# A change to a kernel

A Trainium2 kernel in raw Bass. Each change is traced through the code before it is run; then its result is given, and at the end why.

## The inputs

From the reference program:

~~~python
D_MODEL = 1024
BATCH = 1
SEQ = 128
DEPTH = 2
DEC_BATCH = 1
DEC_SEQ = 512
PAST_LEN = 128
GRID_W = 64
MIX_WIDTH = D_MODEL
CONV_CH = D_MODEL // 4
HYENA_CH = D_MODEL // 4
FOURIER_CH = D_MODEL // 4
HEAD_DIM = 64
N_Q_HEADS = (D_MODEL // 4) // HEAD_DIM
N_KV_HEADS = N_Q_HEADS // 2
Q_PER_KV = N_Q_HEADS // N_KV_HEADS
ATT_CH = N_Q_HEADS * HEAD_DIM
IN_COLS = 2 * CONV_CH + 3 * HYENA_CH + FOURIER_CH + (N_Q_HEADS + 2 * N_KV_HEADS) * HEAD_DIM
CONV_WIDTH = 31
SHORT_WIDTH = 3
HYENA_ORDER = 2
HYENA_EMB = 33
HYENA_FFN = 64
HYENA_DECAY_TARGET = 1e-2
HYENA_FAST_PCT = 0.3
HYENA_SLOW_PCT = 1.5
HYENA_SHIFT = 0.05
WINDOW = 128
ATT_BLOCK = 128
ROPE_BASE = 10000.0
N_GROUPS = 4
EXPERTS_PER_GROUP = 8
N_EXPERTS = N_GROUPS * EXPERTS_PER_GROUP
TOP_K = 2
D_EXPERT = 256
MOE_BLOCK = 256
N_MOD = 6
EPS = 1e-6
NEG_INF = -1e30
kernel_name = "hybrid_prefix_diffusion_trunk_step"
~~~

The reference program's inputs, by name, type and shape:

~~~text
x_prompt: float32 [1, 128, 1024]
x_sample: float32 [1, 512, 1024]
cache_k: float32 [1, 2, 128, 2, 64]
cache_v: float32 [1, 2, 128, 2, 64]
c: float32 [1, 1024]
c_ctx: float32 [1024]
ada_w: float32 [2, 1024, 6144]
ada_b: float32 [2, 6144]
norm1_g: float32 [2, 1024]
norm2_g: float32 [2, 1024]
w_in: float32 [2, 1024, 2048]
conv_dw_w: float32 [2, 31, 256]
conv_dw_b: float32 [2, 256]
conv_ln_g: float32 [2, 256]
conv_ln_b: float32 [2, 256]
hy_short_w: float32 [2, 3, 768]
hy_short_b: float32 [2, 768]
hy_fw1: float32 [2, 33, 64]
hy_fb1: float32 [2, 64]
hy_freq1: float32 [2, 64]
hy_fw2: float32 [2, 64, 64]
hy_fb2: float32 [2, 64]
hy_freq2: float32 [2, 64]
hy_fw3: float32 [2, 64, 1024]
hy_fb3: float32 [2, 1024]
hy_d: float32 [2, 2, 256]
attn_sink: float32 [2, 4]
w_out: float32 [2, 1024, 1024]
router_coarse_w: float32 [2, 1024, 4]
router_coarse_b: float32 [2, 4]
router_fine_w: float32 [2, 1024, 32]
router_fine_b: float32 [2, 32]
exp_gate: float32 [2, 32, 1024, 256]
exp_up: float32 [2, 32, 1024, 256]
exp_down: float32 [2, 32, 256, 1024]
norm_f_g: float32 [1024]
~~~

## The kernel

This version passes the check below. Parts that the changes do not touch are left out, as marked.

~~~python
import numpy as np
import concourse.bass as bass
from concourse import mybir
from contextlib import ExitStack
F32 = mybir.dt.float32
I32 = mybir.dt.int32
U32 = mybir.dt.uint32
ALU = mybir.AluOpType
ACT = mybir.ActivationFunctionType
AX = mybir.AxisListType
P = 128
D = 1024
KC = D // P
LS, LP = 512, 128
T = LS + LP
NT = T // P
DEPTH = 2
CH = 256
# ... lines 19 to 21 left out
FFN = 64
EMB = 33
HD = 64
NG, EPG, NE, FE = 4, 8, 32, 256
TOPK = 2
# ... lines 27 to 41 left out
def constants():
    c = {}
# ... lines 44 to 58 stand in the diff
    fr = np.linspace(1e-4, nb - 1, nb)
    lo, hi = np.log(1e-2) / 1.5, np.log(1e-2) / 0.3
    for L in (LS, LP):
# ... lines 62 to 68 stand in the diff
    inv = 10000.0 ** (-np.arange(16) / 16)
    ang = np.concatenate([(tok // GRID_W)[:, None] * inv, (tok % GRID_W)[:, None] * inv], axis=1)
    c["rope"] = f(np.stack([np.tile(np.cos(ang).T, (4, 1)), np.tile(np.sin(ang).T, (4, 1))], axis=1))
# ... lines 72 to 85 left out
def trunk(nc, io, out):
    ctx = ExitStack()
    with ctx:
        def sem(name):
            return ctx.enter_context(nc.semaphore(name))
        def sb(name, shape, dt=F32):
            return ctx.enter_context(nc.sbuf_tensor(name, shape, dt))
        xT = sb("xT", [P, KC, T])
# ... lines 94 to 105 stand in the diff
        sq = sb("sq", [P, 8, P])
        ident, ones, mean_d, mean_c, rot, tri, mask_l, mask_r = [sq[:, i, :] for i in range(8)]
        iota = sb("iota", [P, P + NT * TOPK + 1])
# ... lines 109 to 120 left out
        fw1 = sb("fw1", [EMB, FFN])
        fw2 = sb("fw2", [FFN, FFN])
        fw3_ = sb("fw3", [P, 2 * 2 * CH])
        fw3 = fw3_[0:FFN + 1, :].rearrange("p (a b c) -> p a b c", a=2, b=2)
# ... lines 125 to 131 left out
        WORK = 8192
        work = sb("work", [P, WORK])
        def at(base, off, *dims):
            n = int(np.prod(dims))
# ... lines 136 to 142 stand in the diff
        yflat = yT[:, :, :].rearrange("p k t -> p (k t)")
# ... lines 144 to 150 left out
        acc = at(work, CW + 2 * GW, 2, CONV)
# ... lines 152 to 158 stand in the diff
        qrope = at(work, 0, 2, LS)
# ... lines 160 to 166 left out
        zs = at(work, 3840, NT, CH)
        ctmp = at(work, 5120, 2, 2, 2, CH)
        h1 = at(work, 2 * T, T)
        h2 = at(work, 3 * T, T)
        fa_ = at(work, 4 * T, T)
        fk_ = at(work, 5 * T, T)
        ftime = at(work, 6 * T, 2, 2, CH)
        fabs = at(work, 6 * T + 1024, 2, 2, CH)
        fsum = at(work, 6 * T + 2048, 2, 2, CH)
# ... lines 176 to 181 stand in the diff
        xg = at(work, 0, SLOTS, HALF)
# ... lines 183 to 204 left out
        top = [rt(NT) for _ in range(2)]
# ... lines 206 to 208 left out
        before = rt(NT + 1, NE)
        lgT = at(work, 7 * D, T)
        ediff = rt(NT)
        emx = rt(NT)
# ... lines 213 to 239 left out
        ps = ctx.enter_context(nc.psum_tensor("ps", [P, 8, 512], F32))
# ... lines 241 to 245 left out
        const_in = sem("const_in")
# ... lines 247 to 258 left out
        fpar_in = sem("fpar_in")
# ... lines 260 to 267 stand in the diff
        par_mm = sem("par_mm")
        par_ev = sem("par_ev")
        mods_ok = sem("mods_ok")
        dchain = sem("dchain")
# ... lines 272 to 294 left out
        fo_x = sem("fo_x")
# ... lines 296 to 301 stand in the diff
        at_ev = sem("at_ev")
# ... lines 303 to 310 left out
        at_pv = sem("at_pv")
# ... lines 312 to 323 stand in the diff
        hy_f = sem("hy_f")
        hy_raw = sem("hy_raw")
        hy_abs = sem("hy_abs")
        hy_eo = sem("hy_eo")
# ... lines 328 to 333 stand in the diff
        k_in = sem("k_in")
        hy_zt = sem("hy_zt")
# ... lines 336 to 341 stand in the diff
        wo_mm = sem("wo_mm")
# ... lines 343 to 350 left out
        ro_sub = sem("ro_sub")
# ... lines 352 to 359 stand in the diff
        ro_tok = sem("ro_tok")
# ... lines 361 to 418 left out
        I_CONV, I_FOUR, I_ATT, I_HY, I_OUT = 8, 9, 10, 11, 12
        def wait_item(eng, i):
            eng.wait_ge(w_full[i % SLOTS], 16 * (i // SLOTS))
        def slot(i, *dims):
            return at(ring[:, i % SLOTS, :], 0, *dims)
        GRP = ((0, LS), (LS, T))
# ... lines 425 to 430 stand in the diff
            eng.sem_clear(go[name])
        block = ctx.enter_context(nc.Block())
        @block.sync
        def _(sp):
# ... lines 435 to 440 left out
            def table(dst, name):
                full = dst[:, :] if len(dst.shape) == 2 else dst[:, :, :]
                sp.dma_start(full, io["c_" + name]).then_inc(const_in, 16)
            ada_first(0, 0)
# ... lines 445 to 453 stand in the diff
# ... lines 454 to 458 left out
# ... lines 459 to 471 stand in the diff
                        sp.wait_ge(k_out, 32)
# ... lines 473 to 479 stand in the diff
                    for q, name in ((0, "exp_gate"), (1, "exp_up")):
                        src = io[name].rearrange("l e (p k) f -> (l e) p (k f)", k=KC)
                        sp.dma_start(gw[:, q, :], src[l * NE + e]).then_inc(wg_full[s], 16)
                def expert_down(s, e):
                    gw = slot(s, 3, KC * FE)
                    src = io["exp_down"].rearrange("l e (p k) f -> (l e) p (k f)", k=2)
                    sp.dma_start(gw[:, 2, :], src[l * NE + e]).then_inc(wd_full[s], 16)
# ... lines 487 to 518 left out
            for t in range(NT):
                sp.wait_ge(hs_ev, 2 * t + 2)
                dst = out["y_sample"][0, t * P:(t + 1) * P, :] if t < 4 else out["y_prompt"][0]
# ... lines 522 to 526 left out
        def _(pool):
# ... lines 528 to 532 left out
            def parameters(l):
# ... lines 534 to 544 left out
                for dst, src in (
# ... lines 546 to 560 left out
                    pool.dma_start(dst, src).then_inc(par_in, 16)
# ... lines 562 to 571 left out
            with pool.Fori(0, DEPTH) as l:
                for o in range(2):
# ... lines 574 to 584 left out
                    for g in range(2):
# ... lines 586 to 594 stand in the diff
# ... lines 595 to 643 left out
        def _(pe):
# ... lines 645 to 662 left out
            with pe.Fori(0, DEPTH) as l:
                def ada(k):
# ... lines 665 to 669 left out
                    for b in range(3):
                        for g in range(4):
                            col = D * g + 512 * b if b < 2 else 4 * D + 512 * g
# ... lines 673 to 675 left out
                def filter_rows(o):
                    for t in range(NT):
# ... lines 678 to 695 stand in the diff
                    last.then_inc(hy_k, 1)
# ... lines 697 to 704 left out
# ... lines 705 to 731 stand in the diff
                nc.tensor.transpose(ps[:, 3, 144:272], ckv[:, 0, :], ident).then_inc(par_mm, 1)
# ... lines 733 to 755 left out
                wait_item(pe, I_FOUR)
                w = slot(I_FOUR, KC, CH)
# ... lines 758 to 789 stand in the diff
                                     ps[:, m, :], ps[:, 2 + m, 0:LP])
# ... lines 791 to 802 left out
                for m in range(3):
# ... lines 804 to 810 stand in the diff
# ... lines 811 to 821 left out
                pe.wait_ge(at_ev, 8)
# ... lines 823 to 835 left out
                def score(i, h):
# ... lines 837 to 839 left out
                    if i < 4:
                        lo, hi = max(i - 1, 0), min(i + 2, 4)
# ... lines 842 to 851 left out
                for i in range(NT):
                    lo, hi = max(i - 1, 0), min(i + 2, 4)
# ... lines 854 to 881 left out
                    for q in range(2):
                        last = nc.tensor.transpose(ps[:, 5, q * P:(q + 1) * P], otok[:, q * P:(q + 1) * P], ident)
# ... lines 884 to 917 stand in the diff
# ... lines 918 to 1020 left out
        def _(act):
            A = nc.scalar.activation
            def squares(ready, step_, base, sq_sem):
                for k in range(KC):
                    act.wait_ge(ready, base + step_ * k)
                    A(hT[:, k, :], xT[:, k, :], ACT.Square).then_inc(sq_sem, 1)
            def root(ms_sem, rt_sem):
                act.wait_ge(ms_sem, 1)
                A(rms[:, 0:LS], ps[:, 0, :], ACT.Sqrt, bias=epsc[:, :]).then_inc(rt_sem, 1)
                A(rms[:, LS:T], ps[:, 1, 0:LP], ACT.Sqrt, bias=epsc[:, :]).then_inc(rt_sem, 1)
# ... lines 1031 to 1035 left out
            for t in range(NT):
                act.wait_ge(xT_mm, t + 1)
                for q in range(2):
                    A(xT[:, 4 * q:4 * q + 4, t * P:(t + 1) * P],
                      ps[:, 4 * (t % 2) + q, :].rearrange("p (k t) -> p k t", k=4), ACT.Copy).then_inc(xT_in, 1)
# ... lines 1041 to 1045 left out
            act.wait_ge(xT_in, 2 * NT)
# ... lines 1047 to 1056 stand in the diff
                        act.wait_ge(hy_eo, n + 1)
# ... lines 1058 to 1073 stand in the diff
                act.wait_ge(mods_ok, 3)
                modulate(0, xn0, h0)
                for c in range(2):
                    act.wait_ge(cv_mm, 2 * c + 1)
                    for (a, b), bank in ((GRP[0], 2 + c), (GRP[1], 6 + c)):
                        last = A(sig[:, c, a:b], ps[:, bank, 0:b - a], ACT.Sigmoid)
                    last.then_inc(cv_sig, 1)
# ... lines 1081 to 1099 stand in the diff
                        for h in range(2):
                            last = A(qraw[m * HD:(m + 1) * HD, h, a:b], ps[h * HD:(h + 1) * HD, bank, 0:b - a], ACT.Copy)
                        last.then_inc(at_ev, 1)
                act.wait_ge(at_mm, 3)
                A(kraw[:, 0:LS], ps[:, 4, :], ACT.Copy).then_inc(at_ev, 1)
                A(kraw[:, LS:T], ps[:, 5, 0:LP], ACT.Copy).then_inc(at_ev, 1)
                act.wait_ge(at_mm, 4)
                A(vtok[:, 0:4, :], ps[:, 6, :].rearrange("p (t c) -> p t c", t=4), ACT.Copy).then_inc(at_ev, 1)
# ... lines 1108 to 1113 stand in the diff
                act.wait_ge(hy_u, 1)
# ... lines 1115 to 1118 left out
# ... lines 1119 to 1124 stand in the diff
                        A(yT[:, c, a:b], acc[:, c, a + o:b + o], ACT.Silu, scale=prmT[:, c, R_LNG:R_LNG + 1],
# ... lines 1126 to 1141 left out
                for i in range(NT):
                    nk = (3, 4, 4, 3, 1)[i]
                    for h in range(4):
# ... lines 1145 to 1147 left out
                        A(probT[:, h, 0:nk * P], ps[:, 4 + h % 2, 0:nk * P], ACT.Copy).then_inc(at_te, 1)
# ... lines 1149 to 1154 left out
                for o in range(2):
                    for c in range(2):
# ... lines 1157 to 1162 stand in the diff
                act.wait_ge(ro_sub, 1)
                A(gexp[:, :, :], gt[:, :, :], ACT.Exp).then_inc(ro_exp, 1)
                for t in range(NT):
                    act.wait_ge(hs_mm, t + 1)
                    if t >= 2:
# ... lines 1168 to 1175 stand in the diff
                turns = act.value_load(nturn[0:1, 0:1], min_val=NE // SLOTS, max_val=NBLK // SLOTS)
                for q in range(2):
                    act.wait_ge(hs_st[q], 16 * ((NT + 1 - q) // 2))
                def rows_out(s):
                    A(xe[:, s, :, :], ps[:, s, :].rearrange("p (k t) -> p k t", k=4), ACT.Copy).then_inc(xe_ok[s], 1)
                act.wait_ge(xt_mm[0], 1)
                rows_out(0)
                with act.Fori(0, turns) as j:
                    for s in range(SLOTS):
# ... lines 1185 to 1190 left out
                        A(ye[:, s, :], ps[:, 6 + s, :], ACT.Copy).then_inc(ye_a[s], 1)
                for s in range(SLOTS):
                    act.wait_ge(y_out[s], turns * 16 + 16)
                for t in range(NT):
# ... lines 1195 to 1197 left out
                    A(ysum[:, t % 2, :], ycomb[:, t % 2, 0, :], ACT.Copy, scale=wgt[0][:, t:t + 1]).then_inc(yc_first, 1)
# ... lines 1199 to 1210 left out
        def _(dve):
            V = nc.vector
            chain = [0]
            def step(ins):
                chain[0] += 1
                ins.then_inc(dchain, 1)
                dve.wait_ge(dchain, chain[0])
# ... lines 1218 to 1221 left out
            def add_square(k, sq_sem, ss_sem):
# ... lines 1223 to 1225 left out
                V.tensor_tensor(hT[:, 0, :], hT[:, 0, :], hT[:, k, :], ALU.add).then_inc(ss_sem, 1)
            def normalise(rt_sem, xn_sem):
                dve.wait_ge(rt_sem, 2)
                step(V.reciprocal(rinv[:, :], rms[:, :]))
                for k in range(KC):
                    V.tensor_tensor(hT[:, k, :], xT[:, k, :], rinv[:, :], ALU.mult).then_inc(xn_sem, 1)
# ... lines 1232 to 1239 left out
            with dve.Fori(0, DEPTH):
# ... lines 1241 to 1243 left out
                def sine_argument(done):
# ... lines 1245 to 1249 left out
                    V.tensor_scalar(a, a, 3.1415925, -3.1415925, ALU.min, ALU.max).then_inc(done, 1)
# ... lines 1251 to 1258 stand in the diff
                    step(last)
                    sine_argument(done)
                for o in range(2):
                    for t in range(NT):
# ... lines 1263 to 1269 stand in the diff
                        V.tensor_tensor(f, ps[:, t % 2, :].rearrange("p (q c) -> p q c", q=2), row(win[:, t, :], 2),
# ... lines 1271 to 1273 left out
                        if t in (0, 4):
                            step(V.tensor_tensor(evod[:, t, 0, :], f[:, 0, :], f[:, 1, :], ALU.add))
                            step(V.tensor_copy(f[0:1, 0, :], evod[0:1, t, 0, :]))
# ... lines 1277 to 1282 stand in the diff
                    step(V.tensor_scalar(rnorm[:, o, :], ps[:, 1, 0:4], EPS, None, ALU.add))
                    V.reciprocal(rnorm[:, o, :], rnorm[:, o, :]).then_inc(hy_rn, 1)
# ... lines 1285 to 1288 left out
                def add_bias(part, p0, p1, bank, r):
                    src = ps[p0:p1, bank:bank + 2, :].rearrange("p b (q r) -> p (b q) r", r=P)[:, :, r:r + 2]
                    bias = ada_b[p0:p1, part, :].rearrange("p (k a) -> p k a", a=1).to_broadcast([p1 - p0, KC, 2])
                    V.tensor_tensor(mods[p0:p1, part, :, :], src, bias, ALU.add).then_inc(mods_ok, 1)
# ... lines 1293 to 1332 left out
                for m in range(3):
                    src, dst = (qraw[:, m, 0:LS], qrope[:, m, :]) if m < 2 else (kraw[:, 0:LS], krope[:, :])
# ... lines 1335 to 1371 left out
                def maximum(i):
# ... lines 1373 to 1383 left out
                    V.tensor_tensor(ast[:, i % 2, 2, :], sink, ast[:, i % 2, 5, :], ALU.subtract).then_inc(at_max, 1)
# ... lines 1385 to 1392 left out
                for o in range(2):
                    for c in range(2):
                        dve.wait_ge(hy_zt, 2 * o + c + 1)
# ... lines 1396 to 1417 stand in the diff
                    if m >= 2:
                        add_square(m - 1, sq1, ss1)
                    dve.wait_ge(wo_mm, m + 1)
                    for g, (a, b) in enumerate(GRP):
                        bank = m % 4 + 4 * g
# ... lines 1423 to 1430 left out
                V.tensor_copy(lgT[0:36, LS:T], ps[0:36, 3, 0:LP]).then_inc(ro_lt, 1)
# ... lines 1432 to 1436 left out
                V.tensor_tensor(gt[:, :, :], lc, bc(gmax[:, :], NG), ALU.subtract).then_inc(ro_sub, 1)
# ... lines 1438 to 1459 left out
                step(V.tensor_tensor(before[:, 2, :], both[:, 0, :], both[:, 1, :], ALU.add))
# ... lines 1461 to 1467 stand in the diff
                step(V.tensor_copy(cnt[:, :], ps[:, 3, NT * NE:(NT + 1) * NE]))
# ... lines 1469 to 1503 left out
                V.tensor_tensor(ohb[:, :, :], ohb[:, :, :], bc(iota[:, P:P + 2 * NT], NBLK + SLOTS), ALU.mult).then_inc(ro_1h, 1)
# ... lines 1505 to 1511 left out
                V.tensor_tensor(tabs[:, :, :], tabi[:, :, :], halfi[:, 0:1].rearrange("p (a b) -> p a b", b=1)
# ... lines 1513 to 1519 stand in the diff
# ... lines 1520 to 1544 left out
def program(nc, arrays):
    io = {}
    for name, a in arrays.items():
        io[name] = nc.dram_tensor("in_" + name, a.shape, mybir.dt.from_np(a.dtype), kind="ExternalInput").ap()
# ... lines 1549 to 1559 left out
~~~

## The check

Each version is built for the chip and then run in the instruction-level simulator with its race detector on. The run must end, and the outputs must be finite and agree with the reference within bounds. A version can fail by a data race, a semaphore race, a deadlock, NaN or inf, wrong values, a read of memory that it has not written, or a refusal by the build. The simulator fills memory that was never written with NaN and refuses most reads of bytes that still belong to an earlier tile.

## Change 1, to the kernel above

~~~diff
--- before.py
+++ after.py
@@ -44,15 +44,21 @@
     f = lambda a: np.ascontiguousarray(a, dtype=np.float32)
     def tile_rows(a):
         return a.reshape(-1, P, a.shape[-1]).transpose(1, 0, 2)
-    for n, L in (("s", LS), ("p", LP)):
-        t = np.arange(L, dtype=np.float64)
-        w = 2 * np.pi * np.outer(t, np.arange(L) + 0.5) / (2 * L)
-        c["fwd_" + n] = f(tile_rows(np.concatenate([np.cos(w), -np.sin(w)], axis=1)))
-        c["inv_" + n] = f(tile_rows(np.concatenate([np.cos(w.T), -np.sin(w.T)], axis=0) / L))
-        g = 2 * np.pi * (np.outer(t, t) % L) / L
-        c["mix_" + n] = f(tile_rows(np.concatenate([np.cos(g), np.sin(g)], axis=1) / np.sqrt(L * CH)))
-    t = np.arange(CH, dtype=np.float64)
-    g = 2 * np.pi * (np.outer(t, t) % CH) / CH
+    t = np.arange(LP, dtype=np.float64)
+    w = 2 * np.pi * np.outer(t, t + 0.5) / (2 * LP)
+    c["fwd_p"] = f(tile_rows(np.concatenate([np.cos(w), -np.sin(w)], axis=1)))
+    c["inv_p"] = f(tile_rows(np.concatenate([np.cos(w.T), -np.sin(w.T)], axis=0) / LP))
+    g = 2 * np.pi * (np.outer(t, t) % LP) / LP
+    c["mix_p"] = f(tile_rows(np.concatenate([np.cos(g), np.sin(g)], axis=1) / np.sqrt(LP * CH)))
+    split = np.arange(LS).reshape(-1, 2).T.reshape(-1)
+    half = np.arange(LS // 2)
+    w = 2 * np.pi * np.outer(split, half + 0.5) / (2 * LS)
+    c["fwd_s"] = f(tile_rows(np.concatenate([np.cos(w), -np.sin(w)], axis=1)))
+    w = w.T.reshape(2, P, LS)
+    c["inv_s"] = f(np.stack([np.cos(w), -np.sin(w)], axis=1).reshape(4, P, LS).transpose(1, 0, 2) / LS)
+    g = 2 * np.pi * (np.outer(split, half) % LS) / LS
+    c["mix_s"] = f(tile_rows(np.concatenate([np.cos(g), np.sin(g)], axis=1) / np.sqrt(LS * CH)))
+    g = 2 * np.pi * (np.outer(np.arange(CH).reshape(-1, 2).T.reshape(-1), np.arange(P)) % CH) / CH
     c["mix_c"] = f(tile_rows(np.concatenate([np.cos(g), -np.sin(g)], axis=1)))
     feat, win = [], []
     nb = (EMB - 1) // 2
@@ -62,7 +68,8 @@
         t = np.linspace(0.0, 1.0, L)[:, None]
         w = 2 * np.pi * np.arange(L)[:, None] / L
         feat.append(np.concatenate([t, np.cos(fr * w), -np.sin(fr * w)], axis=1))
-        win.append(np.exp(-t * np.abs(np.linspace(lo, hi, CH))[None]) + 0.05)
+        rows = np.exp(-t * np.abs(np.linspace(lo, hi, CH))[None]) + 0.05
+        win.append(rows[split] if L == LS else rows)
     c["feat"] = f(np.concatenate(feat).T)
     c["win"] = f(tile_rows(np.concatenate(win)))
     tok = np.arange(LS)
@@ -94,12 +101,13 @@
         hT = sb("hT", [P, KC, T])
         yT = sb("yT", [P, KC, T])
         ring = sb("ring", [P, SLOTS, WSLOT])
-        dft = sb("dft", [P, 4, 2 * LS])
-        inv_s = sb("inv_s", [P, 8, LS])
+        fwd_s = sb("fwd_s", [P, 4, LS])
+        inv_s = sb("inv_s", [P, 4, LS])
+        mix_s = sb("mix_s", [P, 4, LS])
         fwd_p = sb("fwd_p", [P, 1, 2 * LP])
         inv_p = sb("inv_p", [P, 2, LP])
         mix_p = sb("mix_p", [P, 1, 2 * LP])
-        mix_c = sb("mix_c", [P, 2, 2 * CH])
+        mix_c = sb("mix_c", [P, 2, CH])
         feat = sb("feat", [EMB, T])
         win = sb("win", [P, NT, CH])
         rope = sb("rope", [P, 2, LS])
@@ -136,7 +144,7 @@
             v = base[:, off:off + n]
             if len(dims) == 1:
                 return v
-            names = "abcd"[:len(dims)]
+            names = "abcde"[:len(dims)]
             return v.rearrange("p (" + " ".join(names) + ") -> p " + " ".join(names),
                                **{x: d for x, d in zip(names[1:], dims[1:])})
         hflat = hT[:, :, :].rearrange("p k t -> p (k t)")
@@ -152,7 +160,6 @@
         crs = at(work, CW + 2 * GW + 2 * CONV, CONV)
         crn = at(work, CW + 2 * GW + 3 * CONV, CONV)
         fX = at(work, WORK - 3840, NT, CH)
-        fA = at(work, WORK - 2560, 2, 2, T)
         qraw = at(work, WORK - 2560, 2, T)
         kraw = at(work, WORK - 1280, T)
         vtok = at(work, WORK - 640, NT, P)
@@ -176,6 +183,12 @@
         adarow = at(work, 2 * T, 2 * D)
         kspec = at(hflat, 0, 2, NT, CH)
         yspec = at(hflat, 2560, 2, NT, CH)
+        feo = at(yflat, 0, 2, 2, 2, CH)
+        fA = at(yflat, 2560, 2, 2, T)
+        fm = at(yflat, 0, 2, T)
+        ek = at(work, 6912, 2, 2, CH)
+        ez = at(work, 7168, 2, 2, CH)
+        zpm = at(work, 0, 2, 2, 2, CH)
         evod = at(yflat, 0, NT, 2, CH)
         knew = at(yflat, 2560, 2, NT, CH)
         rnorm = sb("rnorm", [P, 2, 4])
@@ -260,8 +273,6 @@
         w_full0 = sem("w_full0")
         w_full1 = sem("w_full1")
         w_used = sem("w_used")
-        cs_in = sem("cs_in")
-        f_in = sem("f_in")
         row_mm = sem("row_mm")
         row_ev = sem("row_ev")
         ada_t = sem("ada_t")
@@ -296,6 +307,8 @@
         fo_xe = sem("fo_xe")
         fo_a = sem("fo_a")
         fo_ae = sem("fo_ae")
+        fo_ac = sem("fo_ac")
+        fo_be = sem("fo_be")
         fo_b = sem("fo_b")
         yc_ok = sem("yc_ok")
         at_mm = sem("at_mm")
@@ -312,12 +325,9 @@
         at_o = sem("at_o")
         at_ot = sem("at_ot")
         yd_ok = sem("yd_ok")
-        hy_m1 = sem("hy_m1")
-        hy_a1 = sem("hy_a1")
-        hy_s1 = sem("hy_s1")
-        hy_m2 = sem("hy_m2")
-        hy_a2 = sem("hy_a2")
-        hy_s2 = sem("hy_s2")
+        hy_lay = sem("hy_lay")
+        hy_phase = sem("hy_phase")
+        hy_sine = sem("hy_sine")
         hy_u = sem("hy_u")
         hy_u1 = sem("hy_u1")
         hy_uc = sem("hy_uc")
@@ -328,6 +338,8 @@
         hy_norm = sem("hy_norm")
         hy_rn = sem("hy_rn")
         hy_k = sem("hy_k")
+        hy_es = sem("hy_es")
+        hy_kd = sem("hy_kd")
         hy_ke = sem("hy_ke")
         hy_sum = sem("hy_sum")
         k_out = sem("k_out")
@@ -336,6 +348,9 @@
         hy_z = sem("hy_z")
         hy_dz = sem("hy_dz")
         hy_fz = sem("hy_fz")
+        hy_ez = sem("hy_ez")
+        hy_y0 = sem("hy_y0")
+        hy_yp = sem("hy_yp")
         hy_y = sem("hy_y")
         hy_inv = sem("hy_inv")
         hy_zn = sem("hy_zn")
@@ -352,8 +367,6 @@
         ro_exp = sem("ro_exp")
         ro_oh = sem("ro_oh")
         ro_rank = sem("ro_rank")
-        ro_sub2 = sem("ro_sub2")
-        ro_exp2 = sem("ro_exp2")
         ro_tab = sem("ro_tab")
         ro_1h = sem("ro_1h")
         ro_tm = sem("ro_tm")
@@ -425,6 +438,8 @@
         def tap(m, j):
             r = R_SW + 3 * j + m // 2
             return prmT[:, m % 2, r:r + 1]
+        def of_tile(t):
+            return slice(t // 2 + 256 * (t % 2), 256 * (t % 2) + 256, 2) if t < 4 else slice(LS, T)
         def last_of_layer(eng, name):
             eng.drain().then_inc(arrived, 1)
             eng.wait_ge(go[name], 1)
@@ -445,9 +460,8 @@
             table(feat, "feat")
             table(win, "win")
             ada_first(0, 1)
-            table(dft, "fwd_s")
-            for dst, name in ((fwd_p, "fwd_p"), (inv_p, "inv_p"), (mix_p, "mix_p"), (mix_c, "mix_c"), (iota, "iota"),
-                              (rope, "rope")):
+            for dst, name in ((fwd_s, "fwd_s"), (fwd_p, "fwd_p"), (inv_p, "inv_p"), (mix_p, "mix_p"), (mix_c, "mix_c"),
+                              (iota, "iota"), (rope, "rope"), (mix_s, "mix_s"), (inv_s, "inv_s")):
                 table(dst, name)
             with sp.Fori(0, DEPTH) as l:
                 ada = io["ada_w"][l].rearrange("(p k) n -> p k n", k=KC)
@@ -459,13 +473,7 @@
                 for i, lo, n, used, count in ((I_CONV, 0, 512, w_used, KC - 1), (I_FOUR, 1280, 256, w_used, KC),
                                               (I_ATT, 1536, 512, cv_mm, 4), (I_HY, 512, 768, fo_x, NT)):
                     sp.wait_ge(used, count)
-                    if i == I_FOUR:
-                        sp.wait_ge(hy_k, 6)
-                        sp.dma_start(dft[:, :, :], io["c_mix_s"]).then_inc(cs_in, 16)
                     sp.dma_start(slot(i, KC, n), win_l[:, :, lo:lo + n]).then_inc(w_full[i % SLOTS], 16)
-                sp.wait_ge(fo_a, 6)
-                sp.dma_start(dft[:, :, :], io["c_fwd_s"]).then_inc(f_in, 16)
-                sp.dma_start(inv_s[:, :, :], io["c_inv_s"]).then_inc(f_in, 16)
                 for i, used, count in ((I_OUT, at_mm, 5), (I_OUT + 1, hy_u, 7)):
                     sp.wait_ge(used, count)
                     if used is hy_u:
@@ -473,7 +481,8 @@
                         sp.dma_start(kspec.rearrange("p q t c -> p (q t c)"), K_dram[0]).then_inc(k_in, 16)
                     h = i - I_OUT
                     sp.dma_start(slot(i, 4, D), wout_l[:, 4 * h:4 * h + 4, :]).then_inc(w_full[i % SLOTS], 16)
-                sp.wait_ge(hy_y, 5)
+                sp.wait_ge(hy_y0, 1)
+                sp.wait_ge(hy_y, 1)
                 sp.dma_start(kspec.rearrange("p q t c -> p (q t c)"), K_dram[1]).then_inc(k_in, 16)
                 def expert(s, e):
                     gw = slot(s, 3, KC * FE)
@@ -586,9 +595,24 @@
                         pool.tensor_tensor(fsum[:, g, 0, :], fsum[:, g, 0, :], fsum[:, g, 1, :], ALU.add).then_inc(hy_sum, 1)
                 pool.wait_ge(mods_ok, 3)
                 modulate_context(0, xn0, hc0)
+                pool.wait_ge(k_out, 32)
+                for c in range(2):
+                    pool.wait_ge(fo_ae, 2 * c + 2)
+                    pool.tensor_tensor(fA[:, c, :, 0:CH], feo[:, c, 0, :, :], feo[:, c, 1, :, :], ALU.add).then_inc(fo_ac, 1)
+                    pool.tensor_tensor(fA[:, c, :, CH:LS], feo[:, c, 0, :, :], feo[:, c, 1, :, :], ALU.subtract) \
+                        .then_inc(fo_ac, 1)
                 pool.wait_ge(at_ev, 8)
                 for q, name in ((0, "state_k"), (1, "state_v")):
                     pool.dma_start(out[name][0, l].rearrange("t h d -> t (h d)"), kvo[:, q, :]).then_inc(kv_out, 16)
+                pool.wait_ge(fo_b, 2)
+                pool.wait_ge(fo_be, 2)
+                pool.tensor_tensor(yT[:, 4, :], fm[:, 0, :], fm[:, 1, :], ALU.add).then_inc(yc_ok, 1)
+                pool.tensor_tensor(yT[:, 5, :], fm[:, 0, :], fm[:, 1, :], ALU.subtract).then_inc(yc_ok, 1)
+                for o in range(2):
+                    pool.wait_ge(hy_yp, o + 1)
+                    pool.tensor_tensor(yspec[:, :, 0, :], zpm[:, 0, 0, :, :], zpm[:, 0, 1, :, :], ALU.add)
+                    pool.tensor_tensor(yspec[:, :, 2, :], zpm[:, 0, 0, :, :], zpm[:, 0, 1, :, :], ALU.subtract) \
+                        .then_inc(hy_y0, 1)
                 modulate_context(1, xn1, hc1)
                 for s in range(SLOTS):
                     pool.dma_start(xg[:, s, :], io["x_prompt"][0][:, 0:HALF]).then_inc(y_out[s], 16)
@@ -678,18 +702,19 @@
                         n = NT * o + t
                         if t >= 2:
                             pe.wait_ge(hy_raw, n - 1)
-                        mm(ps[:, t % 2, :], h2[0:FFN + 1, t * P:(t + 1) * P], fw3[:, :, o, :],
+                        mm(ps[:, t % 2, :], h2[0:FFN + 1, of_tile(t)], fw3[:, :, o, :],
                            start=True, stop=True).then_inc(hy_f, 1)
                 def filter_spectrum(o):
                     pe.wait_ge(hy_eo, NT * (o + 1))
-                    for q in range(2):
-                        for f in range(4):
-                            for t in range(4):
-                                last = mm(ps[:, 2 * q + f // 2, (f % 2) * CH:(f % 2 + 1) * CH],
-                                          dft[:, t, q * LS + f * P:q * LS + (f + 1) * P], evod[:, t, q, :],
-                                          start=(t == 0), stop=(t == 3))
+                    for f in range(2):
+                        for e in range(2):
+                            for q in range(2):
+                                for t in range(2):
+                                    last = mm(ps[:, 2 * f + e, q * CH:(q + 1) * CH],
+                                              fwd_s[:, 2 * e + t, q * CH + f * P:q * CH + (f + 1) * P],
+                                              evod[:, 2 * e + t, q, :], start=(t == 0), stop=(t == 1))
                         last.then_inc(hy_k, 1)
-                    pe.wait_ge(hy_ke, 4 * o + 1)
+                    pe.wait_ge(hy_kd, 2 * o + 1)
                     for q in range(2):
                         last = mm(ps[:, 0, q * CH:(q + 1) * CH], fwd_p[:, 0, q * LP:(q + 1) * LP], evod[:, 4, q, :],
                                   start=True, stop=True)
@@ -705,27 +730,28 @@
                 pe.wait_ge(fpar_in, l * (16 * 8) + 16 * 8)
                 mean_square(ss0, ms0)
                 pe.wait_ge(rt0, 2)
-                pe.wait_ge(const_in, 16 * 9)
+                pe.wait_ge(const_in, 16 * 11)
                 nc.tensor.transpose(ps[0:FFN, 2, 0:4], frow[:, :], ident[0:4, 0:4]).then_inc(row_mm, 1)
                 mm(ps[0:FFN, 0, :], fw1[:, :], feat[:, 0:LS], start=True, stop=True)
-                mm(ps[0:FFN, 1, 0:LP], fw1[:, :], feat[:, LS:T], start=True, stop=True).then_inc(hy_m1, 1)
+                mm(ps[0:FFN, 1, 0:LP], fw1[:, :], feat[:, LS:T], start=True, stop=True).then_inc(hy_lay, 1)
                 ada(2)
-                pe.wait_ge(hy_s1, 1)
+                pe.wait_ge(hy_sine, 1)
                 mm(ps[0:FFN, 0, :], fw2[:, :], h1[0:FFN, 0:LS], start=True, stop=True)
-                mm(ps[0:FFN, 1, 0:LP], fw2[:, :], h1[0:FFN, LS:T], start=True, stop=True).then_inc(hy_m2, 1)
+                mm(ps[0:FFN, 1, 0:LP], fw2[:, :], h1[0:FFN, LS:T], start=True, stop=True).then_inc(hy_lay, 1)
                 ada(3)
-                pe.wait_ge(hy_s2, 1)
+                pe.wait_ge(hy_sine, 2)
                 filter_rows(0)
                 ada(4)
                 filter_spectrum(0)
                 ada(5)
-                pe.wait_ge(hy_ke, 4)
+                pe.wait_ge(hy_ke, 1)
                 pe.wait_ge(hy_rn, 1)
                 filter_rows(1)
                 ada(6)
                 pe.wait_ge(par_in, l * (16 * 17) + 16 * 17)
                 filter_spectrum(1)
-                pe.wait_ge(hy_ke, 8)
+                pe.wait_ge(hy_kd, 4)
+                pe.wait_ge(hy_ke, 2)
                 for c in range(2):
                     nc.tensor.transpose(ps[:, 3, c * ROWS:(c + 1) * ROWS], prm[:, c * P:(c + 1) * P], ident[0:ROWS, 0:ROWS])
                 mm(ps[:, 3, 104:144], ones[0:1, :], brow[:, :], start=True, stop=True)
@@ -758,32 +784,20 @@
                 pe.wait_ge(cv_glu, 2)
                 for t in range(NT):
                     for k in range(KC):
-                        last = mm(ps[:, t, 0:CH], hT[:, k, t * P:(t + 1) * P], w[:, k, :], start=(k == 0), stop=(k == KC - 1))
+                        last = mm(ps[:, t, 0:CH], hT[:, k, of_tile(t)], w[:, k, :], start=(k == 0), stop=(k == KC - 1))
                     last.then_inc(fo_x, 1)
-                pe.wait_ge(cs_in, 16)
                 pe.wait_ge(fo_xe, 5)
                 for c in range(2):
-                    for q in range(2):
-                        for t in range(4):
-                            last = mm(ps[:, (5 + 2 * c + q) % 8, :], fX[:, t, c * P:(c + 1) * P],
-                                      dft[:, t, q * LS:(q + 1) * LS], start=(t == 0), stop=(t == 3))
+                    for e in range(2):
+                        for t in range(2):
+                            last = mm(ps[:, (5 + 2 * c + e) % 8, :], fX[:, 2 * e + t, c:CH:2], mix_s[:, 2 * e + t, :],
+                                      start=(t == 0), stop=(t == 1))
                         last.then_inc(fo_a, 1)
                 for c in range(2):
-                    mm(ps[:, 1 + c, 0:CH], fX[:, 4, c * P:(c + 1) * P], mix_p[:, 0, :], start=True, stop=True) \
-                        .then_inc(fo_a, 1)
-                pe.wait_ge(fo_ae, 6)
-                for m in range(2):
-                    n = 0
-                    for c in range(2):
-                        for q in range(2):
-                            lhs = mix_c[:, c, q * CH + m * P:q * CH + (m + 1) * P]
-                            mm(ps[:, 3 + m, :], lhs, fA[:, c, q, 0:LS], start=(n == 0), stop=(n == 3))
-                            last = mm(ps[:, 5 + m, 0:LP], lhs, fA[:, c, q, LS:T], start=(n == 0), stop=(n == 3))
-                            n += 1
-                    last.then_inc(fo_b, 1)
+                    mm(ps[:, 1 + c, 0:CH], fX[:, 4, c:CH:2], mix_p[:, 0, :], start=True, stop=True).then_inc(fo_a, 1)
                 wait_item(pe, I_ATT)
                 w = slot(I_ATT, KC, 512)
-                pe.wait_ge(yc_ok, 4)
+                pe.wait_ge(fo_ae, 6)
                 for m in range(2):
                     for k in range(KC):
                         last = group(k, KC, lambda k: w[:, k, m * P:(m + 1) * P],
@@ -804,7 +818,16 @@
                     pe.wait_ge(at_ev, 4 if m < 2 else 6)
                     src = qraw[:, m, 0:LS] if m < 2 else kraw[:, 0:LS]
                     mm(ps[:, m, :], rot, src, start=True, stop=True).then_inc(at_rot, 1)
+                pe.wait_ge(fo_ac, 4)
+                pe.wait_ge(at_ev, 8)
+                for c in range(2):
+                    for q in range(2):
+                        lhs = mix_c[:, c, q * P:(q + 1) * P]
+                        mm(ps[:, 3 + c, :], lhs, fA[:, c, q, 0:LS], start=(q == 0), stop=(q == 1))
+                        last = mm(ps[:, 5 + c, 0:LP], lhs, fA[:, c, q, LS:T], start=(q == 0), stop=(q == 1))
+                    last.then_inc(fo_b, 1)
                 pe.wait_ge(cv_tap, 2 * TAPS)
+                pe.wait_ge(fo_be, 2)
                 for c in range(2):
                     mm(ps[:, 5, :], mean_c, acc[:, c, 0:LS], start=(c == 0), stop=(c == 1))
                     last = mm(ps[:, 4, 0:CONV - LS], mean_c, acc[:, c, LS:CONV], start=(c == 0), stop=(c == 1))
@@ -884,34 +907,38 @@
                     last.then_inc(at_ot, 1)
                 pe.wait_ge(yd_ok, NT)
                 pe.wait_ge(hy_uc, 6)
-                pe.wait_ge(f_in, 32)
                 for o in range(2):
                     for c in range(2):
                         if o:
                             pe.wait_ge(hy_zn, c + 1)
                         for t in range(NT):
                             bank, col = (c, t * P) if t < 4 else (2 + c, 0)
-                            last = nc.tensor.transpose(ps[:, bank, col:col + P], u[c][:, t * P:(t + 1) * P], ident)
+                            last = nc.tensor.transpose(ps[:, bank, col:col + P], u[c][:, of_tile(t)], ident)
                         last.then_inc(hy_zt, 1)
                     pe.wait_ge(hy_z, 2 * (o + 1))
                     for q in range(2):
                         last = mm(ps[:, 4, q * CH:(q + 1) * CH], fwd_p[:, 0, q * LP:(q + 1) * LP], zs[:, 4, :],
                                   start=True, stop=True)
                     last.then_inc(hy_fz, 1)
-                    for f in range(4):
-                        for q in range(2):
-                            for t in range(4):
-                                last = mm(ps[:, f, q * CH:(q + 1) * CH],
-                                          dft[:, t, q * LS + f * P:q * LS + (f + 1) * P], zs[:, t, :],
-                                          start=(t == 0), stop=(t == 3))
+                    for f in range(2):
+                        for e in range(2):
+                            for q in range(2):
+                                for t in range(2):
+                                    last = mm(ps[:, 2 * f + e, q * CH:(q + 1) * CH],
+                                              fwd_s[:, 2 * e + t, q * CH + f * P:q * CH + (f + 1) * P], zs[:, 2 * e + t, :],
+                                              start=(t == 0), stop=(t == 1))
                         last.then_inc(hy_fz, 1)
                     for c in range(2):
-                        for f in range(4):
-                            if c == 0:
-                                pe.wait_ge(hy_y, 5 * o + f + 2)
-                            for q in range(2):
-                                mm(ps[:, 6 + c, :], yspec[:, q, f, c * P:(c + 1) * P], inv_s[:, 4 * q + f, :],
-                                   start=(q + f == 0), stop=(q == 1 and f == 3))
+                        for e in range(2):
+                            for f in range(2):
+                                if c == 0 and e == 0:
+                                    if f == 0:
+                                        pe.wait_ge(hy_y0, o + 1)
+                                    else:
+                                        pe.wait_ge(hy_y, 2 * o + 2)
+                                for q in range(2):
+                                    mm(ps[:, 6 + c, e * CH:(e + 1) * CH], yspec[:, q, 2 * e + f, c * P:(c + 1) * P],
+                                       inv_s[:, 2 * f + q, e * CH:(e + 1) * CH], start=(q + f == 0), stop=(q + f == 2))
                         for q in range(2):
                             last = mm(ps[:, 4 + c, 0:P], yspec[:, q, 4, c * P:(c + 1) * P], inv_p[:, q, :],
                                       start=(q == 0), stop=(q == 1))
@@ -1047,10 +1074,10 @@
             with act.Fori(0, DEPTH):
                 squares(xT_in, 0, 2 * NT, sq0)
                 root(ms0, rt0)
-                act.wait_ge(hy_a1, 1)
-                A(h1[0:FFN, :], fa_[0:FFN, :], ACT.Sin).then_inc(hy_s1, 1)
-                act.wait_ge(hy_a2, 1)
-                A(h2[0:FFN, :], fa_[0:FFN, :], ACT.Sin).then_inc(hy_s2, 1)
+                act.wait_ge(hy_phase, 1)
+                A(h1[0:FFN, :], fa_[0:FFN, :], ACT.Sin).then_inc(hy_sine, 1)
+                act.wait_ge(hy_phase, 2)
+                A(h2[0:FFN, :], fa_[0:FFN, :], ACT.Sin).then_inc(hy_sine, 1)
                 for o in range(2):
                     for t in range(NT):
                         n = NT * o + t
@@ -1058,16 +1085,17 @@
                         if n >= 2:
                             act.wait_ge(hy_sum, 7 * ((n - 2) // NT) + (n - 2) % NT + 1)
                         A(fabs[:, t % 2, :, :], ftime[:, t % 2, :, :], ACT.Abs).then_inc(hy_abs, 1)
+                    for f in range(2):
+                        act.wait_ge(hy_k, 3 * o + f + 1)
+                        if o:
+                            act.wait_ge(hy_kd, f + 1)
+                        A(ek[:, f, :, :], ps[:, 2 * f, :].rearrange("p (q c) -> p q c", q=2), ACT.Copy).then_inc(hy_es, 1)
                     if o:
                         act.wait_ge(k_out, 16)
-                    for q in range(2):
-                        act.wait_ge(hy_k, 3 * o + q + 1)
-                        A(knew[:, q, 0:4, :], ps[:, 2 * q:2 * q + 2, :].rearrange("p b (f c) -> p (b f) c", f=2), ACT.Copy) \
-                            .then_inc(hy_ke, 1)
                     act.wait_ge(hy_k, 3 * o + 3)
-                    for q in range(2):
-                        A(knew[:, q, 4, :], ps[:, 0, q * CH:(q + 1) * CH], ACT.Copy).then_inc(hy_ke, 1)
-                    act.wait_ge(hy_ke, 4 * (o + 1))
+                    A(knew[:, :, 4, :], ps[:, 0, :].rearrange("p (q c) -> p q c", q=2), ACT.Copy).then_inc(hy_ke, 1)
+                    act.wait_ge(hy_ke, o + 1)
+                    act.wait_ge(hy_kd, 2 * (o + 1))
                     act.dma_start(K_dram[o], knew.rearrange("p q t c -> p (q t c)")).then_inc(k_out, 16)
                 act.wait_ge(w_used, KC)
                 A(adarow[:, 0:D], ps[:, 4:6, :].rearrange("p b c -> p (b c)"), ACT.Copy).then_inc(row_ev, 1)
@@ -1081,19 +1109,16 @@
                 for t in range(NT):
                     act.wait_ge(fo_x, t + 1)
                     A(fX[:, t, :], ps[:, t, 0:CH], ACT.Copy).then_inc(fo_xe, 1)
-                for c in range(2):
-                    for q in range(2):
-                        act.wait_ge(fo_a, 2 * c + q + 1)
-                        A(fA[:, c, q, 0:LS], ps[:, (5 + 2 * c + q) % 8, :], ACT.Copy).then_inc(fo_ae, 1)
+                act.wait_ge(k_out, 32)
+                for c in range(2):
+                    for e in range(2):
+                        act.wait_ge(fo_a, 2 * c + e + 1)
+                        A(feo[:, c, e, :, :], ps[:, (5 + 2 * c + e) % 8, :].rearrange("p (q t) -> p q t", q=2), ACT.Copy) \
+                            .then_inc(fo_ae, 1)
                 for c in range(2):
                     act.wait_ge(fo_a, 5 + c)
                     A(fA[:, c, :, LS:T], ps[:, 1 + c, 0:CH].rearrange("p (q t) -> p q t", q=2), ACT.Copy) \
                         .then_inc(fo_ae, 1)
-                act.wait_ge(k_out, 32)
-                for m in range(2):
-                    act.wait_ge(fo_b, m + 1)
-                    A(yT[:, 4 + m, 0:LS], ps[:, 3 + m, :], ACT.Copy).then_inc(yc_ok, 1)
-                    A(yT[:, 4 + m, LS:T], ps[:, 5 + m, 0:LP], ACT.Copy).then_inc(yc_ok, 1)
                 for m in range(2):
                     act.wait_ge(at_mm, m + 1)
                     for (a, b), bank in ((GRP[0], m), (GRP[1], 2 + m)):
@@ -1108,6 +1133,10 @@
                 act.wait_ge(at_mm, 5)
                 A(vtok[:, 4, :], ps[:, 7, P:2 * P], ACT.Copy)
                 A(kvo[:, :, :], ps[:, 7, 0:256].rearrange("p (q c) -> p q c", q=2), ACT.Copy).then_inc(at_ev, 1)
+                for c in range(2):
+                    act.wait_ge(fo_b, c + 1)
+                    A(fm[:, c, 0:LS], ps[:, 3 + c, :], ACT.Copy)
+                    A(fm[:, c, LS:T], ps[:, 5 + c, 0:LP], ACT.Copy).then_inc(fo_be, 1)
                 act.wait_ge(ln_ctr, 2)
                 for c in range(2):
                     A(csq[:, c, :], acc[:, c, :], ACT.Square).then_inc(ln_sq, 1)
@@ -1119,6 +1148,7 @@
                 act.wait_ge(ln_var, 1)
                 A(crs[:, 0:LS], ps[:, 5, :], ACT.Sqrt, bias=epsc[:, :]).then_inc(ln_rt, 1)
                 A(crs[:, LS:CONV], ps[:, 4, 0:CONV - LS], ACT.Sqrt, bias=epsc[:, :]).then_inc(ln_rt, 1)
+                act.wait_ge(yc_ok, 2)
                 for c in range(2):
                     act.wait_ge(ln_out, c + 1)
                     for (a, b), o in ((GRP[0], 0), (GRP[1], PAD)):
@@ -1157,6 +1187,9 @@
                         act.wait_ge(hy_zt, 2 * o + c + 1)
                         A(zs[:, 0:4, c * P:(c + 1) * P], ps[:, c, :].rearrange("p (t c) -> p t c", t=4), ACT.Copy)
                         A(zs[:, 4, c * P:(c + 1) * P], ps[:, 2 + c, 0:P], ACT.Copy).then_inc(hy_z, 1)
+                    for f in range(2):
+                        act.wait_ge(hy_fz, 3 * o + 2 + f)
+                        A(ez[:, f, :, :], ps[:, 2 * f, :].rearrange("p (q c) -> p q c", q=2), ACT.Copy).then_inc(hy_ez, 1)
                 squares(x_mid, 2, 2, sq1)
                 root(ms1, rt1)
                 modulate(1, xn1, h1s)
@@ -1168,8 +1201,8 @@
                         act.wait_ge(hs_st[t % 2], 16 * (t // 2))
                     for q in range(2):
                         A(htok[:, t % 2, 512 * q:512 * q + 512], ps[:, 4 + 2 * (t % 2) + q, :], ACT.Copy).then_inc(hs_ev, 1)
-                act.wait_ge(ro_sub2, 1)
-                A(emx[:, :], ediff[:, :], ACT.Exp).then_inc(ro_exp2, 1)
+                act.wait_ge(ro_sub, 2)
+                A(emx[:, :], ediff[:, :], ACT.Exp).then_inc(ro_exp, 1)
                 for s in range(SLOTS):
                     act.sem_inc(ye_a[s])
                 act.wait_ge(ro_tab, 1)
@@ -1251,8 +1284,8 @@
                 dve.wait_ge(row_mm, 1)
                 V.memset(h2[FFN:FFN + 1, :], 1.0)
                 step(V.tensor_copy(frowT[:, :], ps[0:FFN, 2, 0:4]))
-                for n, (mm_sem, done, fb) in enumerate(((hy_m1, hy_a1, 0), (hy_m2, hy_a2, 2))):
-                    dve.wait_ge(mm_sem, 1)
+                for n, (mm_count, done, fb) in enumerate(((1, hy_phase, 0), (2, hy_phase, 2))):
+                    dve.wait_ge(hy_lay, mm_count)
                     for (a, b), bank in ((GRP[0], 0), (GRP[1], 1)):
                         last = V.tensor_scalar(fa_[0:FFN, a:b], ps[0:FFN, bank, 0:b - a], frowT[:, fb:fb + 1],
                                                frowT[:, fb + 1:fb + 2], ALU.add, ALU.mult)
@@ -1263,7 +1296,7 @@
                         n = NT * o + t
                         dve.wait_ge(hy_f, n + 1)
                         if n == 0:
-                            dve.wait_ge(hy_s2, 1)
+                            dve.wait_ge(hy_sine, 2)
                         if n >= 2:
                             dve.wait_ge(hy_abs, n - 1)
                         f = ftime[:, t % 2, :, :]
@@ -1277,6 +1310,13 @@
                             V.memset(f[0:1, 1, :], 0.0).then_inc(hy_eo, 1)
                         else:
                             V.tensor_tensor(evod[:, t, 0, :], f[:, 0, :], f[:, 1, :], ALU.add).then_inc(hy_eo, 1)
+                    if o:
+                        dve.wait_ge(k_out, 16)
+                    for f in range(2):
+                        dve.wait_ge(hy_es, 2 * o + f + 1)
+                        odd = ps[:, 2 * f + 1, :].rearrange("p (q c) -> p q c", q=2)
+                        V.tensor_tensor(knew[:, :, f, :], ek[:, f, :, :], odd, ALU.add)
+                        V.tensor_tensor(knew[:, :, 2 + f, :], ek[:, f, :, :], odd, ALU.subtract).then_inc(hy_kd, 1)
                     if o == 0:
                         normalise(rt0, xn0)
                     dve.wait_ge(hy_norm, o + 1)
@@ -1396,22 +1436,38 @@
                         V.tensor_scalar(u[c], u[c], prmT[:, c, R_HD + o:R_HD + o + 1], None, ALU.mult) \
                             .then_inc(hy_dz, 1)
                     dve.wait_ge(k_in, 16 * (o + 1))
-                    for n, f in enumerate((4, 0, 1, 2, 3)):
-                        dve.wait_ge(hy_fz, 5 * o + n + 1)
-                        z = ps[:, f, :].rearrange("p (q c) -> p q c", q=2)
+                    def times(z, f, n, out_r, out_i):
                         by_r, by_i = ctmp[:, n % 2, 0, :, :], ctmp[:, n % 2, 1, :, :]
                         V.tensor_tensor(by_r, z, row(kspec[:, 0, f, :], 2), ALU.mult)
                         step(V.tensor_tensor(by_i, z, row(kspec[:, 1, f, :], 2), ALU.mult))
-                        V.tensor_tensor(yspec[:, 0, f, :], by_r[:, 0, :], by_i[:, 1, :], ALU.subtract)
-                        V.tensor_tensor(yspec[:, 1, f, :], by_r[:, 1, :], by_i[:, 0, :], ALU.add).then_inc(hy_y, 1)
+                        V.tensor_tensor(out_r, by_r[:, 0, :], by_i[:, 1, :], ALU.subtract)
+                        return V.tensor_tensor(out_i, by_r[:, 1, :], by_i[:, 0, :], ALU.add)
+                    dve.wait_ge(hy_fz, 3 * o + 1)
+                    times(ps[:, 4, :].rearrange("p (q c) -> p q c", q=2), 4, 0, yspec[:, 0, 4, :], yspec[:, 1, 4, :]) \
+                        .then_inc(hy_y, 1)
+                    for f in range(2):
+                        dve.wait_ge(hy_ez, 2 * o + f + 1)
+                        if f == 0 and o:
+                            dve.wait_ge(hy_y0, o)
+                        odd = ps[:, 2 * f + 1, :].rearrange("p (q c) -> p q c", q=2)
+                        V.tensor_tensor(zpm[:, f, 0, :, :], ez[:, f, :, :], odd, ALU.add)
+                        step(V.tensor_tensor(zpm[:, f, 1, :, :], ez[:, f, :, :], odd, ALU.subtract))
+                        times(zpm[:, f, 0, :, :], f, 1, zpm[:, f, 0, 0, :], zpm[:, f, 0, 1, :])
+                        last = times(zpm[:, f, 1, :, :], 2 + f, 0, zpm[:, f, 1, 0, :], zpm[:, f, 1, 1, :])
+                        if f == 0:
+                            last.then_inc(hy_yp, 1)
+                    step(last)
+                    V.tensor_tensor(yspec[:, :, 1, :], zpm[:, 1, 0, :, :], zpm[:, 1, 1, :, :], ALU.add)
+                    V.tensor_tensor(yspec[:, :, 3, :], zpm[:, 1, 0, :, :], zpm[:, 1, 1, :, :], ALU.subtract).then_inc(hy_y, 1)
                     dve.wait_ge(hy_dz, 2 * (o + 1))
                     dve.wait_ge(hy_rn, o + 1)
                     for c in range(2):
                         dve.wait_ge(hy_inv, 2 * o + c + 1)
-                        for g, (a, b) in enumerate(GRP):
-                            src = ps[:, 6 + c, :] if g == 0 else ps[:, 4 + c, 0:P]
-                            last = V.scalar_tensor_tensor(out=u[c][:, a:b], in0=src, scalar=rnorm[:, o, 2 * g + c:2 * g + c + 1],
-                                                          in1=u[c][:, a:b], op0=ALU.mult, op1=ALU.add)
+                        us = u[c][:, 0:LS].rearrange("p (i e) -> p e i", e=2)
+                        V.scalar_tensor_tensor(out=us, in0=ps[:, 6 + c, :].rearrange("p (e i) -> p e i", e=2),
+                                               scalar=rnorm[:, o, c:c + 1], in1=us, op0=ALU.mult, op1=ALU.add)
+                        last = V.scalar_tensor_tensor(out=u[c][:, LS:T], in0=ps[:, 4 + c, 0:P], scalar=rnorm[:, o, 2 + c:3 + c],
+                                                      in1=u[c][:, LS:T], op0=ALU.mult, op1=ALU.add)
                         step(last)
                         V.tensor_tensor(u[c], u[c], u[2 + 2 * o + c], ALU.mult).then_inc(hy_zn, 1)
                 for m in range(KC):
@@ -1461,7 +1517,7 @@
                 for t in range(2, NT - 1):
                     step(V.tensor_tensor(before[:, t + 1, :], before[:, t, :], both[:, t, :], ALU.add))
                 V.tensor_tensor(before[:, NT, :], before[:, NT - 1, :], both[:, NT - 1, :], ALU.add).then_inc(ro_oh, 1)
-                V.tensor_tensor(ediff[:, :], top[1][:, :], top[0][:, :], ALU.subtract).then_inc(ro_sub2, 1)
+                V.tensor_tensor(ediff[:, :], top[1][:, :], top[0][:, :], ALU.subtract).then_inc(ro_sub, 1)
                 V.tensor_scalar(thr[:, :], iota[:, 0:NTHR], float(BR), None, ALU.mult)
                 dve.wait_ge(ro_rank, 1)
                 V.tensor_copy(rank[:, :, :], ps[:, 3, 0:NT * NE].rearrange("p (t n) -> p t n", t=NT))
@@ -1513,7 +1569,7 @@
                                 .to_broadcast([P, 2, NBLK + SLOTS]), ALU.bitwise_or).then_inc(ro_tok, 1)
                 dve.wait_ge(ro_exp, 1)
                 step(V.tensor_reduce(gsum[:, :], gexp[:, :, :], AX.X, ALU.add))
-                dve.wait_ge(ro_exp2, 1)
+                dve.wait_ge(ro_exp, 2)
                 step(V.scalar_tensor_tensor(out=eden[:, :], in0=emx[:, :], scalar=1.0, in1=gsum[:, :], op0=ALU.add, op1=ALU.mult))
                 step(V.reciprocal(wgt[0][:, :], eden[:, :]))
                 step(V.tensor_tensor(wgt[1][:, :], wgt[0][:, :], emx[:, :], ALU.mult))
~~~

### Trace

1. The hunks, in order.
- Constants: `fwd_s`, `mix_s`, `mix_c` and `win` take even/odd (`split`) row order; `inv_s` becomes 4 blocks.
- SBUF: `dft` goes; `fwd_s`, `inv_s`, `mix_s` are [P,4,512]; `mix_c` is [P,2,256].
- Views: `fA` moves to yflat 2560; `feo`, `fm`, `ek`, `ez` and `zpm` are new.
- Semaphores: `cs_in`, `f_in` and several pairs go or merge; `fo_ac`, `fo_be`, `hy_lay`, `hy_phase`, `hy_sine`, `hy_es`, `hy_kd`, `hy_ez`, `hy_y0`, `hy_yp` come.
- Sync: tables are loaded once; the reload of `kspec` now waits on `hy_y0` and `hy_y`.
- Pool: Fourier sums into `fA` and yT 4 and 5; `yspec` tiles 0 and 2.
- PE: half-size transforms, banks 2f+e, `fo_b` moved after the rotations.
- ACT: `ek`, `feo`, `fm`, `ez` copies.
- DVE: `knew` sums, new `times`, strided `us`, merged router semaphores.

2. Is the token order consistent? `of_tile(0)` is 0:256:2, `of_tile(1)` is 256:512:2, `of_tile(2)` is 1:256:2, `of_tile(3)` is 257:512:2, with 128 columns each. `split` lists the 256 evens and then the odds, so its row tiles match. Time 0 is still row 0 of tile 0, as `evod[0:1, t, 0, :]` needs.

3. Does half the spectrum suffice? For frequency 511-f, w' = πt - w, so the cosine gains (-1)^t and the -sin term gains the opposite sign. E-O is therefore the conjugate spectrum for both K and Z, and their product is the conjugate as well. Even times need Y+Yc and odd times Y-Yc. `yspec[:, q, 2 * e + f]` holds the sums in 0 and 1 and the differences in 2 and 3. `inv_s` index 2f+q agrees with the stack on axis 1. The output order (e i) matches `us`. For Fourier, time t+256 flips odd tokens, and channel k+128 flips odd channels, as the Pool lines do. The values agree.

4. Table count: feat, win and nine more make 11, and PE waits `16 * 11`. Before there were nine. Any wait in unprinted lines cannot be judged. The space falls from 32 KiB to 24 KiB per partition for these tables.

5. Filter banks. `filter_spectrum` writes banks 0,1 and then 2,3, each pair followed by `hy_k`. ACT copies the even bank 2f and raises `hy_es`; DVE then reads bank 2f+1 and raises `hy_kd`. May the prompt product overwrite bank 0? PE waits `hy_kd` at 2*o+1, which follows ACT's read of bank 0 through `hy_es`. For o=1, ACT waits `hy_kd` at f+1 before rewriting `ek`. `knew` is rewritten only after `k_out` reaches 16 on both writers. `ek` covers 6912..7936, beyond `fsum`, which ends at 6912. `filter_rows(1)` has `hy_ke` 1 and `hy_rn` 1, the latter issued on DVE after both `hy_kd`. These accesses are ordered.

6. Fourier. `fo_a` uses banks 5,6,7,0 and then 1,2; `fo_ae` 6 frees all of them before the attention products. `fo_b` uses 3 to 6 after `at_ev` 8, and the rotations use 0 to 2. `feo` is yflat 0..2048, `fm` 0..1280, `fA` 2560..5120. Does writing yT 4 (2560..3200) hit `fA` still in use? Pool waits `fo_b` 2, after PE's last read. ACT writes `fm` after `fo_b`, which PE issues only after `fo_ac` 4, so Pool has finished with `feo`. The conv output into yT 0 and 1 waits `yc_ok` 2. Can these waits form a cycle? PE needs `at_ev` 8 from ACT, and ACT reaches its `fo_b` wait only after that; Pool's `at_ev` 8 wait stands before its `fo_b` wait. No cycle appears.

7. Merged semaphores: `ro_sub` has both increments on DVE in order, and ACT waits 1 and then 2. `ro_exp` has both on ACT. `hy_lay`, `hy_phase` and `hy_sine` alternate in handshakes. None can be met by the wrong increment.

8. Hyena, o=0, DVE. `k_in` 16, then `hy_fz` 1, then `times(... 4, 0, ...)` with `.then_inc(hy_y, 1)`: `hy_y` = 1, only tile 4 of `kspec` read. Then f=0: `times(..., f, 1, ...)` reads `kspec` tile 0, `times(..., 2 + f, 0, ...)` reads tile 2, and `last.then_inc(hy_yp, 1)`. Then f=1: DVE waits `hy_ez` 2, forms `zpm[:, 1]`, and reads `kspec` tiles 1 and 3. After `step(last)`, the final subtract raises `hy_y` to 2.

9. Pool, o=0: `hy_yp` 1, two tensor operations into `yspec` 0 and 2, `hy_y0` = 1. This depends only on the f=0 half of DVE's work.

10. Sync: `sp.wait_ge(hy_y0, 1)`, `sp.wait_ge(hy_y, 1)`, then the DMA of `K_dram[1]` over all of `kspec`. Which DVE reads precede it? `hy_y` 1 covers tile 4, and `hy_y0` 1 covers tiles 0 and 2 through `hy_yp`. Tiles 1 and 3 are covered by `hy_y` 2, which is not waited for. The old line waited for 5, the whole o=0 pass. Is another edge hidden in front? The preceding sync work waits `hy_u` and issues the loads of K[0] and the weights, all earlier than these reads. PE's wait for `2 * o + 2` does not bind the sync queue. So the DMA write of tiles 1 and 3 and DVE's reads `row(kspec[:, 0, f, :], 2)` at f=1 and `2 + f` = 3 have no order. The Trainium skill's DMA page leaves ordering to what the issuing engine waits on before it issues; this wait is one increment short.

11. The remaining places. `zpm[:, 0]` for o=1 waits `hy_y0` 1, so Pool's reads are over. `ez` 7168..8192 begins where `ctmp` ends. Pool's o=1 write of `yspec` follows `hy_inv` and `hy_zn`. Inverse banks 4 to 7 follow `hy_y` 2, after bank 4 was read. `zpm` at work 0..2048 depends on unprinted placements of `u` and cannot be closed here.

12. Weighing. Values, banks and handshakes hold where they are printed. The one fault is the reload of `kspec` released at `hy_y` 1 while DVE still has tiles 1 and 3 of the first order to read. On a fast schedule it would also give wrong values, but the race detector should report the unordered pair first, in layer 0. The forecast is a data race in SBUF.

Verdict before the run: it fails with a data race (chance of passing: 6 in 100).

### Result

The version failed with a data race.

~~~text
RaceCondition: Single-core race (core 0)
WRITE(hT) without proper synchronization with prior op READ(hT) which is DVE instruction #269, but this WRITE is only synchronized with DVE instructions through #266. The current op is SDMA packets on HWDGE queue of SP (qSPDynamicHW) engines 0,1,2,3,4,5,6,7,8,9,10,11,12,13,14,15 (#29 on engine 0).
Prior Instruction I-2998 : DVE TensorTensor wait:S[dchain]>=65 out=[dt.float32@work_set+6144:[[8192, 128], [1, 512]]] in=[dt.float32@work_set+1024:[[8192, 128], [1, 512]], dt.float32@hT_set+256:[[5120, 128], [0, 2], [1, 256]]] op=AluOpType.mult 
Current Instruction I-151 :  SP DMACopy wait:S[hy_y]>=1 out=[dt.float32@hT_set:[[5120, 128], [1, 2560]]] in=[dt.float32@k_scratch_set+327680:[[2560, 128], [1, 2560]]] queue=qSPDynamicHW mode=Copy oob_is_err=True cce_op=AluOpType.bypass single_packet=False ant_dge_precooked=True  update:S[k_in]+=16
~~~

## Trying a fix

Step 10 found it: `sp.wait_ge(hy_y, 1)` covers too little. The WRITE is the SP reload of `kspec`, I-151; the READ is DVE #269 at hT+256, tile 1, beyond #266. The reload needs `hy_y` 2, raised after tiles 1 and 3 are read.

~~~diff
--- before.py
+++ after.py
@@ -483,5 +483,5 @@
                     sp.dma_start(slot(i, 4, D), wout_l[:, 4 * h:4 * h + 4, :]).then_inc(w_full[i % SLOTS], 16)
                 sp.wait_ge(hy_y0, 1)
-                sp.wait_ge(hy_y, 1)
+                sp.wait_ge(hy_y, 2)
                 sp.dma_start(kspec.rearrange("p q t c -> p (q t c)"), K_dram[1]).then_inc(k_in, 16)
                 def expert(s, e):
~~~

`hy_y` reaches 2 with the last subtract of the first order, after `step(last)`, so every read of `kspec` tiles 0 to 4 precedes the reload. DVE needs only `k_in` 16 up to there, so no cycle arises, and the third increment follows `k_in` 32. The risk is a second fault that this one hid: the unprinted place of `u` against `zpm` at work 0 to 2048, or a router wait. That weighs little. Chance of passing: 88 in 100.

The patched version passed the check.

The pass bears out the one-line patch; the patched version was not run on a chip. It cures the fault: the reload now waits for the whole f=1 half of DVE's work in the first order, and the rest of the change stands. "DVE needs only `k_in` 16 up to there" holds of `k_in`; DVE also awaits `hy_fz` and `hy_ez`, which do not depend on the reload either. The forecast's `u` and router risks were guesses at left-out lines; the pass shows no fault there.

## Why change 1 failed

The Trainium skill's DMA page states that DMA engines do not wait on semaphores: any wait happens on the issuing sequencer before dispatch. So the reload follows DVE's reads only as far as the sync queue's waits, directly or through other engines, cover them. Before the change, `sp.wait_ge(hy_y, 5)` counted one increment for each of the five tiles, so the reload followed them all. A chip could multiply order 0 by K of order 1, giving wrong values (not run), so the checker is not merely strict.

The trace in hindsight. Step 10 decided it: tiles 4, 0 and 2 are covered, and tiles 1 and 3 would be covered by `hy_y` 2. The message shows the tile 1 read; tile 3 follows from the code and is not named.

Step 11 is false in "Inverse banks 4 to 7 follow `hy_y` 2". In order 0 the first two products into bank 6 (c=0, e=0, f=0, both q) follow `pe.wait_ge(hy_y0, o + 1)` but not `hy_y` 2; the products into bank 4 do follow it. Nothing fails by it.

Steps 4 and 11 left unprinted waits and the placement of `u` open. The pass of the patched version shows that the checker objects to neither.

To carry over. When a buffer's reader is split into parts that raise several semaphores, list for each part that a DMA or another engine is to overwrite which count follows its last read, and check that the writer awaits that count, directly or through other engines.
